# A change to a kernel

A Trainium2 kernel in raw Bass. Each change is traced through the code before it is run; then its result is given, and at the end why.

## The inputs

From the reference program:

~~~python
D_MODEL = 1024
BATCH = 1
SEQ = 512
DEPTH = 1
HG_HEADS = 4
HG_KDIM = 128
HG_VDIM = 128
HG_WIDTH = HG_HEADS * HG_VDIM
HG_FDIM = HG_HEADS * HG_KDIM
HG_CHUNK = 64
ATT_HEADS = 4
ATT_HEAD_DIM = 128
ATT_WIDTH = ATT_HEADS * ATT_HEAD_DIM
IDX_HEADS = 8
IDX_DIM = 64
INDEX_TOPK_MAX = 256
QUERY_BLOCK = 128
D_MIX = HG_WIDTH + ATT_WIDTH
ROPE_THETA = 500000.0
ROPE_FRACTION = 4
D_FF = -(-8 * D_MODEL // (3 * 256)) * 256
N_MOD = 6
EPS = 1e-6
IN_SIZES = (HG_FDIM, HG_FDIM, HG_WIDTH, HG_WIDTH,
            ATT_WIDTH, ATT_WIDTH, ATT_WIDTH,
            IDX_HEADS * IDX_DIM, IDX_DIM, IDX_HEADS)
D_IN = sum(IN_SIZES)
kernel_name = "hymba_hgrn2_dsa_block"
_drawn_inputs = setup_inputs
def setup_inputs(seed: int = 0) -> dict:
    key = jax.random.key(seed)
    ks = jax.random.split(key, 20)
    nrm = lambda k, shape, s: jax.random.normal(k, shape, jnp.float32) * s
    gain = lambda k, shape: 1.0 + 0.02 * jax.random.normal(k, shape, jnp.float32)
    x = nrm(ks[0], (BATCH, SEQ, D_MODEL), 1.0)
    c = nrm(ks[1], (BATCH, D_MODEL), 1.0)
    positions = (jnp.arange(SEQ, dtype=jnp.int32)[None, :]
                 + jax.random.randint(ks[2], (BATCH, 1), 0, 4096, dtype=jnp.int32))
    return {
        "x": x,
        "c": c,
        "positions": positions,
        "w_ada": nrm(ks[3], (DEPTH, D_MODEL, N_MOD * D_MODEL), 0.5 * D_MODEL ** -0.5),
        "b_ada": nrm(ks[4], (DEPTH, N_MOD * D_MODEL), 0.01),
        "norm_pre_mix": gain(ks[5], (DEPTH, D_MODEL)),
        "norm_post_mix": gain(ks[6], (DEPTH, D_MODEL)),
        "norm_pre_ffn": gain(ks[7], (DEPTH, D_MODEL)),
        "norm_post_ffn": gain(ks[8], (DEPTH, D_MODEL)),
        "w_in": nrm(ks[9], (DEPTH, D_MODEL, D_IN), D_MODEL ** -0.5),
        "hgrn_lower_bound": nrm(ks[10], (DEPTH + 1, HG_FDIM), 1.0),
        "hgrn_out_norm": gain(ks[11], (DEPTH, HG_WIDTH)),
        "idx_k_norm_w": gain(ks[12], (DEPTH, IDX_DIM)),
        "idx_k_norm_b": nrm(ks[13], (DEPTH, IDX_DIM), 0.02),
        "w_out": nrm(ks[14], (DEPTH, D_MIX, D_MODEL), D_MIX ** -0.5),
        "w_ffn_in": nrm(ks[15], (DEPTH, D_MODEL, 2 * D_FF), D_MODEL ** -0.5),
        "w_ffn_out": nrm(ks[16], (DEPTH, D_FF, D_MODEL), D_FF ** -0.5),
    }
def setup_inputs(seed=0):
    import zlib
    import numpy as np
    out = dict(_drawn_inputs(seed))
    spreads = {}
    factors = {'b_ada': 3.092,
     'norm_pre_mix': 4.832,
     'norm_post_mix': 8.0,
     'norm_pre_ffn': 22.583,
     'norm_post_ffn': 35.699,
     'hgrn_out_norm': 8.0,
     'idx_k_norm_w': 8.0,
     'idx_k_norm_b': 8.0}
    for name, (base, spread) in spreads.items():
        noise = np.random.default_rng([zlib.crc32(name.encode()), seed]).standard_normal(out[name].shape)
        drawn = base * np.exp(spread * noise) if base else spread * noise
        out[name] = __import__('jax').numpy.asarray(drawn.astype(out[name].dtype))
    for name, factor in factors.items():
        out[name] = (out[name] * factor).astype(out[name].dtype)
    return out
~~~

## The kernel

This version passes the check below. Parts that the changes do not touch are left out, as marked.

~~~python
from contextlib import ExitStack
import numpy as np
import concourse.bass as bass
from concourse import mybir
P = 128
D_MODEL = 1024
SEQ = 512
HG_HEADS = 4
ATT_HEADS = 4
HEAD = 128
IDX_HEADS = 8
IDX_DIM = 64
TOPK = min(256, SEQ // 4)
D_FF = -(-8 * D_MODEL // (3 * 256)) * 256
ROPE_THETA = 500000.0
EPS = 1e-6
KT = D_MODEL // P
TT = SEQ // P
FT = D_FF // P
COL_Q, COL_F, COL_I, COL_G = 0, 512, 1024, 1536
COL_AQ, COL_AK, COL_AV, COL_IQ, COL_IK = 2048, 2560, 3072, 3584, 4096
IK_COLS = IDX_DIM + IDX_HEADS
D_IN = COL_IK + IK_COLS
G_IDX, G_HG, G_ATT, G_OUT, G_FIN, G_FOUT = 0, 5, 21, 33, 41, 85
N_GROUPS = G_FOUT + FT
U_HG, U_ATT, U_OUT, U_FIN, U_FOUT = (1, 1, 1, 2), (5, 5, 5), (9, 9, 9, 6), (11, 11, 11, 8), (22, 22, 22, 19)
ADA_ON_VE, ADA_ON_POOL = (4, 6, 8, 10, 12, 14), (5, 7, 9, 11, 13)
START_ADA = 16
LEVELS = 10
ROUNDS = TOPK // 8
NEG = -1e30
TAKEN = -3e38
C_BADA, C_PRE_MIX, C_POST_MIX, C_PRE_FFN, C_POST_FFN, C_ONORM, C_LB = 0, 48, 56, 64, 72, 80, 84
N_PRM = 92
def build(nc, x, c, positions, w_ada, b_ada, norm_pre_mix, norm_post_mix, norm_pre_ffn, norm_post_ffn, w_in,
          hgrn_lower_bound, hgrn_out_norm, idx_k_norm_w, idx_k_norm_b, w_out, w_ffn_in, w_ffn_out, rope_const, out):
    f32, f32r, u32, i32 = mybir.dt.float32, mybir.dt.float32r, mybir.dt.uint32, mybir.dt.int32
    ALU, ACT = mybir.AluOpType, mybir.ActivationFunctionType
    ds = bass.ds
    ctx = ExitStack()
    with ctx:
        def sb(name, cols, dt=f32, parts=P):
            return ctx.enter_context(nc.sbuf_tensor(name, [parts, cols], dt))
        def sem(name):
            return ctx.enter_context(nc.semaphore(name))
        h_hi, h_lo = sb("h_hi", KT * SEQ, f32r), sb("h_lo", KT * SEQ, f32r)
        w_raw = [sb(f"w_raw{s}", 1024) for s in range(4)]
        w_hi = [sb(f"w_hi{s}", 1024, f32r) for s in range(4)]
        w_lo = [sb(f"w_lo{s}", 1024, f32r) for s in range(4)]
        mix = sb("mix", KT * SEQ)
        act = sb("act", FT * SEQ)
        res = sb("res", 5376)
        score = sb("score", 1152)
        bias = sb("bias", 1280)
        rope = sb("rope", 2048)
        adaw = [sb(f"adaw{s}", 1024) for s in range(2)]
        ada_part = sb("ada_part", 4 * P)
        gate_ffn = sb("gate_ffn", D_MODEL)
        masks = sb("masks", 7 * P)
        ident = sb("ident", P)
        ones = sb("ones", P)
        dup = sb("dup", P)
        swap_head = sb("swap_head", 32, parts=32)
        swap_idx = sb("swap_idx", P)
        prm_rows = sb("prm_rows", P)
        c_rows = sb("c_rows", P, parts=KT)
        prm = sb("prm", N_PRM)
        rc = sb("rc", 4)
        knorm = sb("knorm", 2)
        silu_c = sb("silu_c", KT)
        mod = sb("mod", 48)
        scale_mix, scale_ffn = sb("scale_mix", KT), sb("scale_ffn", KT)
        gate_cols = sb("gate_cols", 2 * KT)
        hg_par = sb("hg_par", 3 * HG_HEADS)
        hp, hp_out = sb("hp", 2), sb("hp_out", 1)
        lb_diff = sb("lb_diff", HG_HEADS)
        eps = sb("eps", 1)
        w_tok = sb("w_tok", IDX_HEADS * TT)
        ss, rstd = sb("ss", 16), sb("rstd", 8)
        top8 = sb("top8", 24)
        mx, nmx, rs, ri = sb("mx", TT), sb("nmx", TT), sb("rs", TT), sb("ri", TT)
        def part(t, at, n=SEQ):
            return t[:, at:at + n]
        f_, q_sig, q_raw, g_sig, g_raw, q_f, k_b, tot, i_t, i_tok, o_sq, o_rstd, o_n = (
            part(act, n * SEQ) for n in range(13))
        att_hg = act[:, 13 * SEQ:13 * SEQ + 2560]
        at_diag = att_hg.rearrange("p (c x) -> p c x", x=SEQ + P)[:, :, 0:P]
        xn = part(act, 0, TT * D_MODEL)
        h32 = [part(act, n) for n in (4096, 4608, 9728, 10752)]
        junk = part(act, 5120, 1024)
        y_tmp = [part(act, 6144), part(act, 6656)]
        diag = part(act, 0, 2048)
        ang = [part(act, 7168 + SEQ * n) for n in range(4)]
        pos_i = part(act, 9216)
        pos, turn_fix = part(act, 5120), part(act, 5632)
        f_w, g_w = part(act, 9216), part(act, 9728)
        xr = part(res, 0, TT * D_MODEL)
        iq = part(res, 0, 2048)
        ik, ikw, r_tmp = part(res, 2048), part(res, 2560), part(res, 3072)
        relu = [part(res, 3584), part(res, 4096)]
        r_tmp2 = part(res, 4608)
        pt = part(res, 0, 2048)
        aq, ak, av, av_tok = part(res, 2048), part(res, 2560), part(res, 3072), part(res, 3584)
        p_off = [4096, 4224, 4480, 4864]
        probs = [part(res, p_off[t], P * (t + 1)) for t in range(TT)]
        gate_mix = part(score, 0, 1024)
        s_off = [None, 0, 256, 640]
        b_off = [0, 128, 384, 768]
        sc_t = [None] + [part(score, s_off[t], P * (t + 1)) for t in range(1, TT)]
        bias_t = [part(bias, b_off[t], P * (t + 1)) for t in range(TT)]
        cos_h, sin_h, cos_i, sin_i = (part(rope, n * SEQ) for n in range(4))
        late_part = part(act, 3072)
        silu_g = [part(adaw[0], 0), part(adaw[0], SEQ)]
        start_slot = ([part(mix, n * 1024, 1024) for n in range(4)] +
                      [part(t, at, 1024) for t, at in ((adaw[0], 0), (adaw[1], 0), (act, 9728), (score, 0), (bias, P),
                                                       (res, 4096), (act, 6144), (gate_ffn, 0))])
        ps = [ctx.enter_context(nc.psum_tensor(f"ps{b}", [P, SEQ], f32)) for b in range(8)]
        const_step, consts = sem("const_step"), sem("consts")
        c_loaded, c_mm, masks_ok = sem("c_loaded"), sem("c_mm"), sem("masks_ok")
        prm_loaded, pos_loaded = sem("prm_loaded"), sem("pos_loaded")
        x_loaded = [sem(f"x_loaded{t}") for t in range(TT)]
        start_loaded = [sem(f"start_loaded{n}") for n in range(START_ADA)]
        x_again = sem("x_again")
        prm_mm, prm_ok, silu_ok, lbd_ok, lb_ok = (sem(n) for n in ("prm_mm", "prm_ok", "silu_ok", "lbd_ok", "lb_ok"))
        small = sem("small")
        ada_loaded = [sem(f"ada_loaded{s}") for s in range(2)]
        ada_used, mod_ok, scale_ok = sem("ada_used"), sem("mod_ok"), sem("scale_ok")
        ada_step, ada_sum = sem("ada_step"), sem("ada_sum")
        ada_start, ada_first, ada_late = sem("ada_start"), sem("ada_first"), sem("ada_late")
        w_loaded = [sem(f"w_loaded{s}") for s in range(4)]
        hi_ok, lo_ok, group_done = sem("hi_ok"), sem("lo_ok"), sem("group_done")
        acc_free = [sem(f"acc_free{b}") for b in range(2)]
        ang_step, sin_ok = sem("ang_step"), sem("sin_ok")
        ss_ok, ln_ok, rstd_ok, xn_ok = sem("ss_ok"), sem("ln_ok"), sem("rstd_ok"), sem("xn_ok")
        xt_mm, h32_even, h32_odd, hhi_ok, hlo_ok = (sem(n) for n in ("xt_mm", "h32_even", "h32_odd", "hhi_ok", "hlo_ok"))
        idx_raw, idx_swap, idx_t, idx_ok = sem("idx_raw"), sem("idx_swap"), sem("idx_t"), sem("idx_ok")
        ikm_mm, ikc_ok, iksq_ok, ikv_mm, ikln, ikr_ok = (sem(n) for n in (
            "ikm_mm", "ikc_ok", "iksq_ok", "ikv_mm", "ikln", "ikr_ok"))
        ikn_step, ikn_ok, ikd_mm, ik_ok, wt_mm, wt_ok = (sem(n) for n in (
            "ikn_step", "ikn_ok", "ikd_mm", "ik_ok", "wt_mm", "wt_ok"))
        sc_mm, sc_relu, sc_acc, causal_ok = sem("sc_mm"), sem("sc_relu"), sem("sc_acc"), sem("causal_ok")
        top_max, top_rep, bias_ok = sem("top_max"), sem("top_rep"), sem("bias_ok")
        f_sig, f_ok, hp_ok, q_ok, i_raw, iv_mm, iv_ok, g_ok = (sem(n) for n in (
            "f_sig", "f_ok", "hp_ok", "q_ok", "i_raw", "iv_mm", "iv_ok", "g_ok"))
        outer_out = sem("outer_out")
        lvl_ready, lvl_mm, lvl_out, tot_ok = sem("lvl_ready"), sem("lvl_mm"), sem("lvl_out"), sem("tot_ok")
        o_mm, osq_ok, oss_mm, oln_ok, ors_ok, on_ok, hg_out = (sem(n) for n in (
            "o_mm", "osq_ok", "oss_mm", "oln_ok", "ors_ok", "on_ok", "hg_out"))
        a_raw, a_swap, a_t, a_rope, v_mm, v_ok = (sem(n) for n in ("a_raw", "a_swap", "a_t", "a_rope", "v_mm", "v_ok"))
        lg_mm, lg_ok, nm_ok, exp_ok, ri_ok, p_ok, pt_mm, pt_ok, pv_mm, att_out = (sem(n) for n in (
            "lg_mm", "lg_ok", "nm_ok", "exp_ok", "ri_ok", "p_ok", "pt_mm", "pt_ok", "pv_mm", "att_out"))
        raw_taken, tile_done, yb_ok = sem("raw_taken"), sem("tile_done"), sem("yb_ok")
        gc_ok, diag_ok, gate_mm, gate_ok = sem("gc_ok"), sem("diag_ok"), sem("gate_mm"), sem("gate_ok")
        xs_hi, xs_ok = sem("xs_hi"), sem("xs_ok")
        ysq_ok, yln_ok, yrs_ok, yt_ok, res_ok = (sem(n) for n in ("ysq_ok", "yln_ok", "yrs_ok", "yt_ok", "res_ok"))
        silu_done, act_ok = [sem(f"silu_done{v}") for v in range(2)], [sem(f"act_ok{v}") for v in range(2)]
        stored = sem("stored")
        sp_waits, po_waits, ve_waits, te_waits = sem("sp_waits"), sem("po_waits"), sem("ve_waits"), sem("te_waits")
        block = ctx.enter_context(nc.Block())
        def idx_slot(n):
            return (n + 3) % 4, (1 if n == 4 else 0)
        @block.sync
        def _(sp):
            def wait_apart(s, value):
                sp.wait_ge(s, value)
                sp.sem_inc(sp_waits, 1)
            sp.dma_start(c_rows[:, :], c.rearrange("o (n p) -> (o n) p", p=P)).then_inc(c_loaded, 16)
            for t in range(TT):
                sp.dma_start(xr[:, t * D_MODEL:(t + 1) * D_MODEL], x[0, t * P:(t + 1) * P, :]).then_inc(x_loaded[t], 16)
            def ada_cols(col):
                return w_ada[0].rearrange("(k p) n -> p k n", p=P)[:, :, ds(col * P, P)]
            for n in range(START_ADA):
                if n == 4:
                    rows = [(C_BADA, b_ada, 48), (C_PRE_MIX, norm_pre_mix, 8), (C_POST_MIX, norm_post_mix, 8),
                            (C_PRE_FFN, norm_pre_ffn, 8), (C_POST_FFN, norm_post_ffn, 8), (C_ONORM, hgrn_out_norm, 4)]
                    for at, src, n in rows:
                        sp.dma_start(prm_rows[at:at + n, :], src.rearrange("o (n p) -> (o n) p", p=P)).then_inc(prm_loaded, 16)
                    sp.dma_start(prm_rows[C_LB:C_LB + 8, :],
                                 hgrn_lower_bound.rearrange("o (n p) -> (o n) p", p=P)).then_inc(prm_loaded, 16)
                    sp.dma_start(pos_i[:, :].bitcast(i32), positions.broadcast_to([P, SEQ])).then_inc(pos_loaded, 16)
                    sp.dma_start(rc[:, :], rope_const).then_inc(pos_loaded, 16)
                    sp.dma_start(knorm[0:IDX_DIM, 0:1], idx_k_norm_w.rearrange("o p -> p o")).then_inc(pos_loaded, 16)
                    sp.dma_start(knorm[0:IDX_DIM, 1:2], idx_k_norm_b.rearrange("o p -> p o")).then_inc(pos_loaded, 16)
                if n >= len(start_slot):
                    sp.wait_ge(ada_used, n - len(start_slot) + 1)
                sp.dma_start(start_slot[n % len(start_slot)].rearrange("p (k n) -> p k n", k=KT),
                             ada_cols(n)).then_inc(start_loaded[n], 16)
            def load_cols(src, col, n, slot):
                sp.dma_start(w_raw[slot][:, 0:KT * n].rearrange("p (k n) -> p k n", k=KT),
                             src[0].rearrange("(k p) n -> p k n", p=P)[:, :, ds(col, n)]).then_inc(w_loaded[slot], 16)
            def load_rows(src, k, slot):
                sp.dma_start(w_raw[slot][:, :], src[0][ds(k * P, P), :]).then_inc(w_loaded[slot], 16)
            for n in range(4):
                load_cols(w_in, COL_IQ + n * P, P, idx_slot(n)[0])
            sp.wait_ge(lo_ok, 1)
            load_cols(w_in, COL_IK, IK_COLS, 3)
            hg_cols = (COL_F, COL_Q, COL_I, COL_G)
            def load_hg(h, j):
                wait_apart(lo_ok, h * 4 + (j + 2))
                load_cols(w_in, h * P + hg_cols[j], P, j)
            def load_att(h, j):
                wait_apart(lo_ok, h * 3 + (19 + j))
                load_cols(w_in, h * P + (COL_AQ, COL_AK, COL_AV)[j], P, j)
            def load_out(k, free):
                wait_apart(lo_ok, free)
                load_rows(w_out, k, k % 4)
            def load_ada(col, c):
                sp.dma_start(adaw[c % 2][:, :].rearrange("p (k n) -> p k n", k=KT),
                             ada_cols(col)).then_inc(ada_loaded[c % 2], 16)
            def load_gates_ada(s, c):
                if isinstance(s, int) and s == 0 and c < 2:
                    sp.wait_ge(ada_used, START_ADA)
                else:
                    wait_apart(ada_step, s * 16 + (4 * c - 4))
                load_ada(s * 2 + ((16, 17, 40, 41)[c]), c)
            def load_norm_ada(h, pair):
                if isinstance(h, int) and h == 1 and pair == 0:
                    sp.wait_ge(ada_step, 16 * HG_HEADS + 16)
                else:
                    wait_apart(ada_late, h * 32 + (16 * pair - 32))
                for c in range(2):
                    load_ada(h * 4 + (24 + 2 * pair + c), c)
            def load_first_norm_ada(c):
                sp.wait_ge(ada_step, 16 * HG_HEADS + 4 * c - 4)
                load_ada(24 + c, c)
            for j in range(4):
                load_hg(0, j)
            load_gates_ada(0, 0)
            load_gates_ada(0, 1)
            load_hg(1, 0)
            load_hg(1, 1)
            with sp.Fori(0, 2) as s:
                load_hg(s + 1, 2)
                load_gates_ada(s, 2)
                load_hg(s + 1, 3)
                load_gates_ada(s, 3)
                load_hg(s + 2, 0)
                load_gates_ada(s + 1, 0)
                load_hg(s + 2, 1)
                load_gates_ada(s + 1, 1)
            load_hg(3, 2)
            load_gates_ada(2, 2)
            load_hg(3, 3)
            load_gates_ada(2, 3)
            load_att(0, 0)
            load_gates_ada(3, 0)
            load_att(0, 1)
            load_gates_ada(3, 1)
            load_att(0, 2)
            load_gates_ada(3, 2)
            load_gates_ada(3, 3)
            load_att(1, 0)
            load_first_norm_ada(0)
            load_att(1, 1)
            load_first_norm_ada(1)
            load_att(1, 2)
            load_first_norm_ada(2)
            load_att(2, 0)
            load_first_norm_ada(3)
            load_att(2, 1)
            load_norm_ada(1, 0)
            load_att(2, 2)
            load_norm_ada(1, 1)
            load_att(3, 0)
            load_norm_ada(2, 0)
            load_att(3, 1)
            load_att(3, 2)
            load_norm_ada(2, 1)
            load_out(0, 31)
            load_norm_ada(3, 0)
            load_out(1, 32)
            load_norm_ada(3, 1)
            load_out(2, 33)
            load_out(3, 33)
            load_out(4, 34)
            for k in range(5, KT):
                load_out(k, 30 + k)
            sp.wait_ge(att_out, ATT_HEADS)
            for t in range(TT):
                sp.dma_start(xr[:, t * D_MODEL:(t + 1) * D_MODEL], x[0, t * P:(t + 1) * P, :]).then_inc(x_again, 16)
            with sp.Fori(0, FT // 2) as i:
                for u, (tile, half) in enumerate(((0, 0), (0, 1), (1, 0), (1, 1))):
                    wait_apart(lo_ok, i * 4 + (G_FIN - 3 + u))
                    load_cols(w_ffn_in, i * 256 + (half * D_FF + tile * P), P, u)
            with sp.Fori(0, FT // 4) as i:
                for u in range(4):
                    wait_apart(lo_ok, i * 4 + (G_FOUT - 3 + u))
                    load_rows(w_ffn_out, i * 4 + u, u)
            for k in range(FT // 4 * 4, FT):
                sp.wait_ge(lo_ok, G_FOUT - 3 + k)
                load_rows(w_ffn_out, k, k % 4)
            for t in range(TT):
                sp.wait_ge(res_ok, 8 + 2 * (t + 1))
                sp.dma_start(out[0, t * P:(t + 1) * P, :], xr[:, t * D_MODEL:(t + 1) * D_MODEL]).then_inc(stored, 16)
            sp.wait_ge(stored, 16 * TT)
        @block.gpsimd
        def _(pool):
            steps = [0]
            def step(ins):
                steps[0] += 1
                ins.then_inc(const_step, 1)
                pool.wait_ge(const_step, steps[0])
            step(pool.memset(ones[:, :], 1.0))
            step(pool.memset(eps[:, :], EPS))
            step(pool.affine_select(out=ident[:, :], in_=ones[:, :], compare_op=ALU.is_equal, fill=0.0, base=0,
                                    pattern=[[-1, P]], channel_multiplier=1))
            for half in range(2):
                step(pool.tensor_copy(dup[0:IDX_DIM, half * IDX_DIM:(half + 1) * IDX_DIM],
                                      ident[0:IDX_DIM, 0:IDX_DIM]))
            step(pool.memset(swap_head[:, :], 0.0))
            for lo in range(2):
                step(pool.affine_select(out=swap_head[:, 16 * lo:16 * lo + 16], in_=swap_head[:, 16 * lo:16 * lo + 16],
                                        compare_op=ALU.not_equal, fill=1.0, base=0 if lo else -16,
                                        pattern=[[-1, 16]], channel_multiplier=1))
            step(pool.memset(swap_idx[:, :], 0.0))
            for lo in range(2):
                v = swap_idx[:, :].rearrange("p (b n) -> p b n", b=2)[:, :, 8 * lo:8 * lo + 8]
                step(pool.affine_select(out=v, in_=v, compare_op=ALU.not_equal, fill=1.0, base=0 if lo else -8,
                                        pattern=[[-IDX_DIM, 2], [-1, 8]], channel_multiplier=1))
            step(pool.memset(bias_t[0], 0.0))
            step(pool.affine_select(out=bias_t[0], in_=bias_t[0], compare_op=ALU.is_ge, fill=NEG, base=0,
                                    pattern=[[-1, P]], channel_multiplier=1))
            pool.memset(top8[:, :], 0.0).then_inc(consts, 1)
            def level_mask(n):
                h, nb = 1 << n, P >> (n + 1)
                m = masks[:, n * P:(n + 1) * P]
                v = m.rearrange("p (b two h) -> p b two h", b=nb, two=2)
                step(pool.memset(m, 1.0))
                step(pool.memset(v[:, :, 0, :], 0.0))
                step(pool.affine_select(out=m, in_=m, compare_op=ALU.is_ge, fill=0.0, base=0,
                                        pattern=[[-2 * h, nb], [0, 2 * h]], channel_multiplier=1))
                step(pool.affine_select(out=m, in_=m, compare_op=ALU.is_ge, fill=0.0, base=h - 1,
                                        pattern=[[2 * h, nb], [0, 2 * h]], channel_multiplier=-1))
            def split_lo(g, slot, n=1024):
                pool.wait_ge(hi_ok, g + 1)
                pool.tensor_tensor(w_lo[slot][:, 0:n], w_raw[slot][:, 0:n], w_hi[slot][:, 0:n].bitcast(f32),
                                   ALU.subtract).then_inc(lo_ok, 1)
            def wait_apart(s, value):
                pool.wait_ge(s, value)
                pool.sem_inc(po_waits, 1)
            def ada_column(s, c):
                wait_apart(ada_loaded[c % 2], s * 32 + (c // 2 * 16 + 16))
                if c == 0 and not (isinstance(s, int) and s == 0):
                    wait_apart(ada_sum, s)
                ada_product(adaw[c % 2], ada_part[:, c * P:(c + 1) * P], ada_step, s * 16 + 4 * c)
            def ada_product(w, dst, counter, done):
                pool.tensor_tensor(w[:, :].rearrange("p (k n) -> p k n", k=KT), w[:, :].rearrange("p (k n) -> p k n", k=KT),
                                   silu_c[:, :, None].to_broadcast([P, KT, P]), ALU.mult).then_inc(counter, 1)
                for n, half in enumerate((4 * P, 2 * P, P)):
                    wait_apart(counter, done + (n + 1))
                    pool.tensor_tensor(dst if half == P else w[:, 0:half], w[:, 0:half], w[:, half:2 * half],
                                       ALU.add).then_inc(counter, 1)
            pool.wait_ge(silu_ok, 1)
            for n, c in enumerate(ADA_ON_POOL):
                pool.wait_ge(start_loaded[c], 16)
                w = start_slot[c % len(start_slot)]
                ada_product(w, w[:, 0:P], ada_first, 4 * n)
            for n in range(5):
                split_lo(n, idx_slot(n)[0], KT * IK_COLS if n == 4 else 1024)
                if n in (1, 2):
                    for m in (range(0, 4), range(4, 7))[n - 1]:
                        level_mask(m)
            pool.sem_inc(masks_ok, 1)
            split_lo(G_HG, 0)
            split_lo(G_HG + 1, 1)
            def stage_hg(h):
                for j, slot in enumerate((2, 3, 0, 1)):
                    split_lo(h * 4 + (G_HG + 2 + j), slot)
                    ada_column(h, j)
            def stage_att(h):
                for j, slot in enumerate((2, 0, 1)):
                    split_lo(h * 3 + (G_ATT + 2 + j), slot)
            for j, slot in enumerate((2, 3, 0, 1)):
                split_lo(G_HG + 2 + j, slot)
            for c in range(4):
                ada_column(0, c)
            with pool.Fori(1, HG_HEADS) as h:
                stage_hg(h)
            for j, slot in enumerate((2, 0, 1)):
                split_lo(G_ATT + 2 + j, slot)
                ada_column(HG_HEADS, j)
            ada_column(HG_HEADS, 3)
            with pool.Fori(1, ATT_HEADS) as h:
                stage_att(h)
            def split_x_lo(k):
                pool.wait_ge(xs_hi, k + 1)
                part_k = slice(k * SEQ, (k + 1) * SEQ)
                pool.tensor_tensor(h_lo[:, part_k], mix[:, part_k], h_hi[:, part_k].bitcast(f32),
                                   ALU.subtract).then_inc(xs_ok, 1)
# ... lines 390 to 404 left out
        def _(sc):
            def split_hi(slot, use, free, n=1024):
                sc.wait_ge(w_loaded[slot], use * 16 + 16)
                if free is not None:
                    sc.wait_ge(group_done, free)
                sc.activation(w_hi[slot][:, 0:n], w_raw[slot][:, 0:n], ACT.Copy).then_inc(hi_ok, 1)
# ... lines 411 to 428 left out
            def norm_hi(seen, shift_at, scale_cols):
                for k in range(0, KT, 2):
                    n = KT * seen + k
                    sc.wait_ge(xt_mm, n + 2)
                    if k >= 4:
                        sc.wait_ge(hlo_ok, n - 2)
                    sc.activation(h32[(k + 1) % 4], ps[k + 1][:, :], ACT.Identity, scale=scale_cols[:, k + 1:k + 2],
                                  bias=mod[:, shift_at + k + 1:shift_at + k + 2]).then_inc(h32_odd, 1)
                    sc.wait_ge(h32_even, n // 2 + 1)
                    sc.activation(h_hi[:, k * SEQ:(k + 1) * SEQ], h32[k % 4], ACT.Copy).then_inc(hhi_ok, 1)
                    sc.wait_ge(h32_odd, n // 2 + 1)
                    sc.activation(h_hi[:, (k + 1) * SEQ:(k + 2) * SEQ], h32[(k + 1) % 4], ACT.Copy).then_inc(hhi_ok, 1)
# ... lines 441 to 444 left out
            def sines(n):
                sc.wait_ge(ang_step, (12, 14, 25, 27)[n])
                sc.activation((cos_i, sin_i, cos_h, sin_h)[n], ang[(2, 3, 0, 1)[n]], ACT.Sin).then_inc(sin_ok, 1)
# ... lines 448 to 451 left out
            for n in range(5):
                rows = IK_COLS if n == 4 else P
                sc.wait_ge(group_done, n + 1)
                sc.activation(ikw[0:rows, :] if n == 4 else iq[:, n * SEQ:(n + 1) * SEQ], ps[n % 2][0:rows, :],
                              ACT.Copy).then_inc(acc_free[n % 2], 1)
                if n < 3:
# ... lines 458 to 465 left out
            sc.wait_ge(ikc_ok, 1)
            sc.activation(relu[0][0:IDX_DIM, :], r_tmp[0:IDX_DIM, :], ACT.Square).then_inc(iksq_ok, 1)
            sc.wait_ge(ikv_mm, 1)
            sc.activation(relu[1][0:IDX_DIM, :], ps[6][0:IDX_DIM, :], ACT.Ln, scale=1.0 / IDX_DIM,
                          bias=eps[0:IDX_DIM, :]).then_inc(ikln, 1)
            sc.wait_ge(ikln, 1)
            sc.activation(relu[1][0:IDX_DIM, :], relu[1][0:IDX_DIM, :], ACT.Exp, scale=-0.5).then_inc(ikr_ok, 1)
            def hg_f(hh):
                sc.wait_ge(group_done, hh * 4 + (G_HG + 1))
                if not (isinstance(hh, int) and hh == 0):
                    sc.wait_ge(raw_taken, hh)
                sc.activation(f_, ps[1][:, :], ACT.Sigmoid).then_inc(f_sig, 1)
                split_hi(2, hh + U_HG[2], hh * 4 + 4)
            def hg_q(hh):
                sc.wait_ge(group_done, hh * 4 + (G_HG + 2))
                sc.activation(q_sig, ps[0][:, :], ACT.Sigmoid)
                sc.activation(q_raw, ps[0][:, :], ACT.Copy).then_inc(q_ok, 1)
                split_hi(3, hh + U_HG[3], hh * 4 + 5)
            def hg_i(hh):
                sc.wait_ge(group_done, hh * 4 + (G_HG + 3))
                sc.activation(i_t, ps[1][:, :], ACT.Copy).then_inc(i_raw, 1)
                split_hi(0, hh + (U_HG[0] + 1), hh * 4 + 6)
            def hg_g(hh):
                sc.wait_ge(group_done, hh * 4 + (G_HG + 4))
                sc.activation(g_sig, ps[0][:, :], ACT.Sigmoid)
                sc.activation(g_raw, ps[0][:, :], ACT.Copy).then_inc(g_ok, 1)
                split_hi(1, hh + (U_HG[1] + 1), hh * 4 + 7)
            def outer_levels(h):
                sc.wait_ge(lvl_mm, h * LEVELS + 9)
                sc.activation(att_hg[:, P:2 * P], ps[2][:, 0:P], ACT.Copy)
                sc.activation(att_hg[:, 2 * SEQ + 3 * P:3 * SEQ], ps[2][:, P:2 * P], ACT.Copy).then_inc(outer_out, 1)
                sc.wait_ge(lvl_mm, h * LEVELS + 10)
                sc.activation(att_hg[:, 0:2 * SEQ].rearrange("p (c t) -> p c t", c=2)[:, :, 2 * P:4 * P],
                              ps[3][:, :].rearrange("p (c t) -> p c t", c=2), ACT.Copy).then_inc(outer_out, 1)
            def att_raw(h, js=(0, 1, 2)):
                for j, dst in ((j, (aq, ak, av)[j]) for j in js):
                    sc.wait_ge(group_done, h * 3 + (G_ATT + j + 1))
                    sc.activation(dst, ps[(1, 0, 1)[j]][:, :], ACT.Copy).then_inc(a_raw, 1)
                    if j == 0:
                        split_hi(2, h + U_ATT[2], h * 3 + 21)
                    else:
                        split_hi(j - 1, h + (U_ATT[j - 1] + 1), h * 3 + (G_ATT + j))
# ... lines 508 to 529 left out
            sc.activation(w_tok[:, :], ps[7][:, 0:IDX_HEADS * TT], ACT.Copy,
                          scale=float(IDX_HEADS ** -0.5 * IDX_DIM ** -0.5)).then_inc(wt_ok, 1)
            sc.activation(hg_par[:, :].rearrange("p (h n) -> p h n", n=3)[:, :, 1], lb_diff[:, :],
                          ACT.Sigmoid).then_inc(lb_ok, 1)
# ... lines 534 to 551 left out
            def split_x_hi(k):
                sc.activation(h_hi[:, k * SEQ:(k + 1) * SEQ], mix[:, k * SEQ:(k + 1) * SEQ], ACT.Copy).then_inc(xs_hi, 1)
# ... lines 554 to 556 left out
                def put_pt(t):
                    sc.wait_ge(pt_mm, h * 4 + (t + 1))
                    sc.activation(pt.rearrange("p (s t) -> p s t", s=TT)[:, 0:t + 1, t * P:(t + 1) * P],
                                  ps[4 + t % 2][:, 0:P * (t + 1)].rearrange("p (s t) -> p s t", s=t + 1),
                                  ACT.Copy).then_inc(pt_ok, 1)
# ... lines 562 to 640 left out
        def _(ve):
            V = nc.vector
            def wait_apart(s, value):
                ve.wait_ge(s, value)
                ve.sem_inc(ve_waits, 1)
# ... lines 646 to 650 left out
            def astep(ins):
                steps[0] += 1
                ins.then_inc(ang_step, 1)
                ve.wait_ge(ang_step, steps[0])
            def norm_rows(seen, t):
                ve.wait_ge(rstd_ok, TT * seen + t + 1)
                V.tensor_scalar(xn[:, t * D_MODEL:(t + 1) * D_MODEL], xr[:, t * D_MODEL:(t + 1) * D_MODEL],
                                rstd[:, t:t + 1], None, ALU.mult).then_inc(xn_ok, 1)
            for t in range(TT):
                norm_rows(0, t)
            def angles(kind, second_half):
                a, turns = ang[2 * kind + 1], ang[2 * kind]
                if not second_half:
                    astep(V.tensor_scalar(a, pos, rc[:, 2 * kind:2 * kind + 1], None, ALU.mult))
                    astep(V.tensor_scalar(turns, a, float(1 / two_pi), None, ALU.mult))
                    astep(V.tensor_scalar(turns, turns, float(1.5 * 2 ** 23), None, ALU.add))
# ... lines 667 to 673 left out
                astep(V.tensor_scalar(turns, turns, 3.1415925, -3.1415925, ALU.min, ALU.max))
                astep(V.tensor_scalar(a, a, rc[:, 2 * kind + 1:2 * kind + 2], None, ALU.mult))
                astep(V.tensor_scalar(a, a, 3.1415925, -3.1415925, ALU.min, ALU.max))
            ve.wait_ge(consts, 1)
            def norm_features(seen, shift_at, scale_cols):
                def lo(k):
                    ve.wait_ge(hhi_ok, KT * seen + k + 1)
                    V.tensor_tensor(h_lo[:, k * SEQ:(k + 1) * SEQ], h32[k % 4],
                                    h_hi[:, k * SEQ:(k + 1) * SEQ].bitcast(f32), ALU.subtract).then_inc(hlo_ok, 1)
# ... lines 683 to 694 left out
            def ada_pair(cols, dsts, counter, done):
                for k in range(KT):
                    for n, (w, dst) in enumerate(zip(cols, dsts)):
                        ck = silu_c[:, k:k + 1]
                        if k == 0:
                            ins = V.tensor_scalar(dst, w[:, 0:P], ck, None, ALU.mult)
                        else:
                            wait_apart(counter, done + (2 * k + n - 1))
                            ins = V.scalar_tensor_tensor(out=dst, in0=w[:, k * P:(k + 1) * P], scalar=ck, in1=dst,
                                                         op0=ALU.mult, op1=ALU.add)
                        ins.then_inc(counter, 1)
            ve.wait_ge(silu_ok, 1)
            for n in range(0, len(ADA_ON_VE), 2):
                pair = ADA_ON_VE[n:n + 2]
                for c in pair:
                    ve.wait_ge(start_loaded[c], 16)
# ... lines 711 to 725 left out
            norm_features(0, 0, scale_mix)
            ve.wait_ge(pos_loaded, 64)
            astep(V.tensor_copy(pos, pos_i[:, :].bitcast(i32)))
            angles(1, False)
            angles(1, True)
            ve.wait_ge(sin_ok, 2)
            def rotate(dst, partner, cos, sin, n, t1, t2):
                V.tensor_tensor(t1, dst, cos, ALU.mult)
                V.tensor_tensor(t2, partner, sin, ALU.mult).then_inc(idx_t, 1)
                ve.wait_ge(idx_t, n + 1)
                V.tensor_tensor(dst, t1, t2, ALU.add).then_inc(idx_ok, 1)
            for n in range(4):
# ... lines 738 to 741 left out
                if n < 2:
                    angles(0, n == 1)
            kd = slice(0, IDX_DIM)
            ve.wait_ge(ikm_mm, 1)
            ve.wait_ge(idx_ok, 4)
            V.scalar_tensor_tensor(out=r_tmp[kd, :], in0=ps[6][kd, :], scalar=-1.0 / IDX_DIM, in1=ikw[kd, :],
                                   op0=ALU.mult, op1=ALU.add).then_inc(ikc_ok, 1)
            ve.wait_ge(ikr_ok, 1)
            ve.wait_ge(ikc_ok, 1)
            V.tensor_tensor(r_tmp[kd, :], r_tmp[kd, :], relu[1][kd, :], ALU.mult).then_inc(ikn_step, 1)
            ve.wait_ge(ikn_step, 1)
            V.tensor_scalar(r_tmp[kd, :], r_tmp[kd, :], knorm[kd, 0:1], knorm[kd, 1:2], ALU.mult,
                            ALU.add).then_inc(ikn_ok, 1)
            ve.wait_ge(idx_swap, 5)
# ... lines 756 to 779 left out
            def head_tail(h):
                V.tensor_copy(hp_out[:, :], hg_par[:, ds(h * 3 + 2, 1)]).then_inc(hp_ok, 1)
                ve.wait_ge(ors_ok, h + 1)
                V.tensor_tensor(o_n, ps[7][:, :], o_rstd, ALU.mult).then_inc(on_ok, 1)
                ve.wait_ge(on_ok, h + 1)
                ve.wait_ge(hp_ok, h * 2 + (2 if isinstance(h, int) and h == HG_HEADS - 1 else 3))
                V.scalar_tensor_tensor(out=mix[:, ds(h * SEQ, SEQ)], in0=o_n, scalar=hp_out[:, :], in1=g_w,
                                       op0=ALU.mult, op1=ALU.mult).then_inc(hg_out, 1)
                ve.wait_ge(hg_out, h + 1)
            def hg_body(h):
                def find_eight(n):
                    t = n % 3 + 1
                    if not (isinstance(h, int) and h == 0 and n < 3):
                        wait_apart(top_rep, h * 12 + (n - 2))
                    V.max(top8[:, 8 * (t - 1):8 * t], sc_t[t]).then_inc(top_max, 1)
                def take_eight(n):
                    t = n % 3 + 1
                    wait_apart(top_max, h * 12 + (n + 1))
                    V.match_replace(out=sc_t[t], in_to_replace=top8[:, 8 * (t - 1):8 * t], in_values=sc_t[t],
                                    imm_value=TAKEN).then_inc(top_rep, 1)
# ... lines 800 to 808 left out
                t_off = 0
                src = f_w
                for st in range(LEVELS):
                    half = 0 if st == 0 else 1 << (st - 1)
# ... lines 813 to 815 left out
                    elif st < LEVELS - 1:
                        nb = SEQ // (2 * half)
                        qv = q_f.rearrange("p (b two h) -> p b two h", two=2, h=half)
                        kv = k_b.rearrange("p (b two h) -> p b two h", two=2, h=half)
                        tv = src.rearrange("p (b two) -> p b two", two=2)
                        if st > 1:
                            ve.wait_ge(tot_ok, h * 8 + (st - 1))
# ... lines 823 to 827 left out
                        V.tensor_tensor(nxt, tv[:, :, 0], tv[:, :, 1], ALU.mult).then_inc(tot_ok, 1)
                        src, t_off = nxt, t_off + nb
                    rounds = ((0,), (), (1,), (2, 3), (4,), (5, 6), (7,), (8, 9), (10,), (11,))[st]
                    for n in rounds:
# ... lines 832 to 856 left out
            def adaln_set(h):
                ve.wait_ge(ada_sum, h + (HG_HEADS + 1))
                V.tensor_tensor(mod[:, ds(h * 4 + 24, 4)], ps[5][:, 0:4], prm[:, ds(h * 4 + 24, 4)],
                                ALU.add).then_inc(mod_ok, 1)
            def late_ada(h, pair):
                for c in range(2):
                    wait_apart(ada_loaded[c], h * 32 + (HG_HEADS * 32 + 16 * pair + 16))
                ada_pair([adaw[c] for c in range(2)], [late_part[:, (2 * pair + c) * P:(2 * pair + c + 1) * P]
                                                       for c in range(2)], ada_late, h * 32 + (16 * pair - 32))
# ... lines 866 to 883 left out
                def normalise(t):
                    ve.wait_ge(exp_ok, h * 4 + (t + 1))
                    V.reciprocal(ri[:, t:t + 1], rs[:, t:t + 1]).then_inc(ri_ok, 1)
                    ve.wait_ge(ri_ok, h * 4 + (t + 1))
                    V.tensor_scalar(probs[t], probs[t], ri[:, t:t + 1], None, ALU.mult).then_inc(p_ok, 1)
# ... lines 889 to 952 left out
            def split_act(k, slot):
                at = slice(slot * SEQ, (slot + 1) * SEQ)
                ve.wait_ge(group_done, k + (G_FOUT - 3))
                V.tensor_copy(h_hi[:, at], act[:, ds(k * SEQ, SEQ)]).then_inc(xs_hi, 1)
                ve.wait_ge(xs_hi, k + (KT + 1))
                V.tensor_tensor(h_lo[:, at], act[:, ds(k * SEQ, SEQ)], h_hi[:, at].bitcast(f32),
                                ALU.subtract).then_inc(xs_ok, 1)
            for v in range(2):
# ... lines 961 to 970 left out
        def _(te):
            mm = nc.tensor.matmul
            def feature_step(k, slot, bank, rows=P):
                wh = w_hi[slot][:, k * rows:(k + 1) * rows]
                wl = w_lo[slot][:, k * rows:(k + 1) * rows]
                hh, hl = h_hi[:, k * SEQ:(k + 1) * SEQ], h_lo[:, k * SEQ:(k + 1) * SEQ]
                for n, (a, b) in enumerate(((wh, hh), (wh, hl), (wl, hh))):
                    last = mm(ps[bank][0:rows, :], a, b, start=(k == 0 and n == 0), stop=(k == KT - 1 and n == 2))
                if k == KT - 1:
                    last.then_inc(group_done, 1)
            def feature_group(g, slot, bank, rows=P, h_count=None):
                te.wait_ge(lo_ok, g + 1)
                for k in range(KT):
                    if h_count is not None:
                        te.wait_ge(hlo_ok, h_count + k + 1)
                    feature_step(k, slot, bank, rows)
            def row_tile(slot, x_slot, t, first=False, last_one=False):
                at = x_slot * SEQ + t * P
                xh, xl = h_hi[:, at:at + P], h_lo[:, at:at + P]
                for b in range(2):
                    wh, wl = (w[slot][:, b * SEQ:(b + 1) * SEQ] for w in (w_hi, w_lo))
                    for n, (a, w) in enumerate(((xh, wh), (xh, wl), (xl, wh))):
                        last = mm(ps[2 * t + b][:, :], a, w, start=(first and n == 0), stop=(last_one and n == 2))
                return last
            def row_group(g, slot, x_slot, count, first=False):
                te.wait_ge(lo_ok, g + 1)
                te.wait_ge(xs_ok, count)
                for t in range(TT):
                    last = row_tile(slot, x_slot, t, first)
                last.then_inc(group_done, 1)
            def last_rows(g0, slots, x_slots, count):
                for t in range(TT):
                    for n in range(4):
                        if t == 0:
                            te.wait_ge(lo_ok, g0 + n + 1)
                            te.wait_ge(xs_ok, count + n + 1)
                        last = row_tile(slots[n], x_slots[n], t, last_one=(n == 3))
                        if t == TT - 1:
                            last.then_inc(group_done, 1)
                        elif n == 3:
                            last.then_inc(tile_done, 1)
# ... lines 1012 to 1015 left out
            def transpose_tile(k, t):
                return nc.tensor.transpose(ps[k][:, t * P:(t + 1) * P],
                                           xn[:, t * D_MODEL + k * P:t * D_MODEL + (k + 1) * P], ident[:, :])
            own = [n for n in range(START_ADA) if n not in ADA_ON_VE and n not in ADA_ON_POOL]
            for i, n in enumerate(own + sorted(ADA_ON_VE + ADA_ON_POOL)):
                if i == len(own) - 1:
                    te.wait_ge(prm_loaded, 16 * 7)
                    nc.tensor.transpose(ps[7][:, START_ADA:START_ADA + N_PRM], prm_rows[0:N_PRM, :],
                                        ident[0:N_PRM, 0:N_PRM]).then_inc(prm_mm, 1)
                    te.wait_ge(xn_ok, TT)
# ... lines 1026 to 1029 left out
                if i >= len(own):
                    if n in ADA_ON_VE:
                        te.wait_ge(ada_start, (ADA_ON_VE.index(n) // 2 + 1) * 2 * KT)
                    else:
                        te.wait_ge(ada_first, (ADA_ON_POOL.index(n) + 1) * 4)
                    mm(ps[7][:, n:n + 1], start_slot[n % len(start_slot)][:, 0:P], ones[:, 0:1], start=True,
                       stop=True).then_inc(ada_used, 1)
# ... lines 1037 to 1046 left out
            def idx_partner(n):
                te.wait_ge(acc_free[n % 2], n // 2 + 1)
                if n:
                    te.wait_ge(idx_ok, n)
                mm(ps[6][:, :], swap_idx[:, :], iq[:, n * SEQ:(n + 1) * SEQ], start=True,
                   stop=True).then_inc(idx_swap, 1)
# ... lines 1053 to 1058 left out
            def hg_project(hh, start, end):
                for j, k in ((s // KT, s % KT) for s in range(start, end)):
                    if k == 0:
                        te.wait_ge(lo_ok, hh * 4 + (G_HG + j + 1))
                        if j >= 2:
                            te.wait_ge((f_sig, q_ok)[j - 2], hh + 1)
                        elif isinstance(hh, int) and hh == 0:
                            te.wait_ge(acc_free[1 - j], 2 + j)
                        else:
                            te.wait_ge((i_raw, g_ok)[j], hh)
                    feature_step(k, j, 1 - j % 2)
            def att_project(h, start, end):
                for j, k in ((s // KT, s % KT) for s in range(start, end)):
                    if k == 0:
                        te.wait_ge(lo_ok, h * 3 + (G_ATT + j + 1))
                        if isinstance(h, int) and h == 0:
                            te.wait_ge((i_raw, g_ok, a_raw)[j], (HG_HEADS, HG_HEADS, 1)[j])
                        elif j != 1:
                            te.wait_ge(a_raw, h * 3 + j // 2)
                    feature_step(k, j, 1 - j % 2)
            def ada_sums(src):
                for c in range(4):
                    last = mm(ps[5][:, c:c + 1], src[:, c * P:(c + 1) * P], ones[:, 0:1], start=True, stop=True)
                last.then_inc(ada_sum, 1)
            kd = slice(0, IDX_DIM)
            te.wait_ge(acc_free[0], 3)
            for t in range(TT):
                last = mm(ps[7][:, t * IDX_HEADS:(t + 1) * IDX_HEADS], ikw[IDX_DIM:IK_COLS, t * P:(t + 1) * P],
                          ident[IDX_DIM:IK_COLS, IDX_DIM:IK_COLS], start=True, stop=True)
            last.then_inc(wt_mm, 1)
            te.wait_ge(idx_ok, 4)
# ... lines 1090 to 1103 left out
            for t in range(1, TT):
                for h in range(IDX_HEADS):
                    rows = slice(IDX_DIM * (h % 2), IDX_DIM * (h % 2) + IDX_DIM)
                    if n >= 4:
                        te.wait_ge(sc_relu, n - 3)
                    mm(ps[2 + n % 4][:, 0:P * (t + 1)], iq[rows, (h // 2) * SEQ + t * P:(h // 2) * SEQ + (t + 1) * P],
                       ik[rows, 0:P * (t + 1)], start=True, stop=True).then_inc(sc_mm, 1)
                    n += 1
            te.wait_ge(sc_relu, 24)
# ... lines 1113 to 1131 left out
                def project(n):
                    if last_head:
                        att_project(0, n * 24 // 32, (n + 3 if n < 27 else n + 2) * 24 // 32)
                    else:
                        hg_project(h + 1, n, n + 3 if n < 27 else n + 2)
# ... lines 1137 to 1167 left out
            def att_body(h, first, last):
                def partner(n, src):
                    te.wait_ge(a_raw, h * 3 + (n + 1))
                    if n:
                        te.wait_ge(a_rope, h * 2 + n)
                    te.sem_inc(te_waits, 1)
                    mm(ps[6][0:32, :], swap_head[:, :], src[0:32, :], start=True, stop=True).then_inc(a_swap, 1)
                def logits(t):
                    if t >= 2:
                        te.wait_ge(lg_ok, h * 4 + (t - 1))
                    mm(ps[2 + t % 2][:, 0:P * (t + 1)], aq[:, t * P:(t + 1) * P], ak[:, 0:P * (t + 1)], start=True,
                       stop=True).then_inc(lg_mm, 1)
                def fill(start, end):
                    if not last:
                        att_project(h + 1, start, end)
                def out_fill(k):
                    if last:
                        te.wait_ge(lo_ok, G_OUT + k + 1)
                        te.wait_ge(xs_ok, k + 1)
                        row_tile(k, k, 0, first=(k == 0))
# ... lines 1188 to 1253 left out
            def fin_pass(i, first):
                for u in range(4):
                    if not first:
                        te.wait_ge(act_ok[u // 2], i)
                    feature_group(i * 4 + (G_FIN + u), u, u, h_count=KT if first and u == 0 else None)
# ... lines 1259 to 1272 left out
_INS = ["x", "c", "positions", "w_ada", "b_ada", "norm_pre_mix", "norm_post_mix", "norm_pre_ffn", "norm_post_ffn",
        "w_in", "hgrn_lower_bound", "hgrn_out_norm", "idx_k_norm_w", "idx_k_norm_b", "w_out", "w_ffn_in", "w_ffn_out"]
def rope_constants():
    rc = np.zeros((P, 4), np.float32)
    rc[:, 1] = rc[:, 3] = 1.0
    for at, dim in ((0, HEAD), (2, IDX_DIM)):
        half = dim // 8
        freq = (np.float32(ROPE_THETA) ** (-np.arange(half, dtype=np.float32) / np.float32(half))).astype(np.float32)
        for start in range(0, P, dim):
            for j in range(half):
                rc[start + j, at:at + 2] = freq[j], -1.0
                rc[start + half + j, at:at + 2] = freq[j], 1.0
    return rc
def kernel(**inputs):
    import concourse.bacc as bacc
# ... lines 1288 to 1290 left out
    given = {n: np.ascontiguousarray(inputs[n]) for n in _INS}
    given["rope_const"] = rope_constants()
    for name, a in given.items():
        arrays[f"in_{name}"] = a
        args.append(nc.dram_tensor(f"in_{name}", a.shape, mybir.dt.from_np(a.dtype), kind="ExternalInput").ap())
    out = nc.dram_tensor("out_0", (1, SEQ, D_MODEL), mybir.dt.float32, kind="ExternalOutput").ap()
# ... lines 1297 to 1300 left out
~~~

## The check

Each version is built for the chip and then run in the instruction-level simulator with its race detector on. The run must end, and the outputs must be finite and agree with the reference within bounds. A version can fail by a data race, a semaphore race, a deadlock, NaN or inf, wrong values, a read of memory that it has not written, or a refusal by the build. The simulator fills memory that was never written with NaN and refuses most reads of bytes that still belong to an earlier tile.

## Change 1, to the kernel above

~~~diff
--- before.py
+++ after.py
@@ -24,7 +24,7 @@
 G_IDX, G_HG, G_ATT, G_OUT, G_FIN, G_FOUT = 0, 5, 21, 33, 41, 85
 N_GROUPS = G_FOUT + FT
 U_HG, U_ATT, U_OUT, U_FIN, U_FOUT = (1, 1, 1, 2), (5, 5, 5), (9, 9, 9, 6), (11, 11, 11, 8), (22, 22, 22, 19)
-ADA_ON_VE, ADA_ON_POOL = (4, 6, 8, 10, 12, 14), (5, 7, 9, 11, 13)
+ADA_ON_VE, ADA_ON_POOL = (4, 6, 7, 9, 10, 12, 14, 15), (5, 8, 11)
 START_ADA = 16
 LEVELS = 10
 ROUNDS = TOPK // 8
@@ -170,21 +170,21 @@
             def ada_cols(col):
                 return w_ada[0].rearrange("(k p) n -> p k n", p=P)[:, :, ds(col * P, P)]
             for n in range(START_ADA):
-                if n == 4:
+                if n == 8:
                     rows = [(C_BADA, b_ada, 48), (C_PRE_MIX, norm_pre_mix, 8), (C_POST_MIX, norm_post_mix, 8),
                             (C_PRE_FFN, norm_pre_ffn, 8), (C_POST_FFN, norm_post_ffn, 8), (C_ONORM, hgrn_out_norm, 4)]
                     for at, src, n in rows:
                         sp.dma_start(prm_rows[at:at + n, :], src.rearrange("o (n p) -> (o n) p", p=P)).then_inc(prm_loaded, 16)
                     sp.dma_start(prm_rows[C_LB:C_LB + 8, :],
                                  hgrn_lower_bound.rearrange("o (n p) -> (o n) p", p=P)).then_inc(prm_loaded, 16)
-                    sp.dma_start(pos_i[:, :].bitcast(i32), positions.broadcast_to([P, SEQ])).then_inc(pos_loaded, 16)
-                    sp.dma_start(rc[:, :], rope_const).then_inc(pos_loaded, 16)
-                    sp.dma_start(knorm[0:IDX_DIM, 0:1], idx_k_norm_w.rearrange("o p -> p o")).then_inc(pos_loaded, 16)
-                    sp.dma_start(knorm[0:IDX_DIM, 1:2], idx_k_norm_b.rearrange("o p -> p o")).then_inc(pos_loaded, 16)
                 if n >= len(start_slot):
                     sp.wait_ge(ada_used, n - len(start_slot) + 1)
                 sp.dma_start(start_slot[n % len(start_slot)].rearrange("p (k n) -> p k n", k=KT),
                              ada_cols(n)).then_inc(start_loaded[n], 16)
+            sp.dma_start(pos_i[:, :].bitcast(i32), positions.broadcast_to([P, SEQ])).then_inc(pos_loaded, 16)
+            sp.dma_start(rc[:, :], rope_const).then_inc(pos_loaded, 16)
+            sp.dma_start(knorm[0:IDX_DIM, 0:1], idx_k_norm_w.rearrange("o p -> p o")).then_inc(pos_loaded, 16)
+            sp.dma_start(knorm[0:IDX_DIM, 1:2], idx_k_norm_b.rearrange("o p -> p o")).then_inc(pos_loaded, 16)
             def load_cols(src, col, n, slot):
                 sp.dma_start(w_raw[slot][:, 0:KT * n].rearrange("p (k n) -> p k n", k=KT),
                              src[0].rearrange("(k p) n -> p k n", p=P)[:, :, ds(col, n)]).then_inc(w_loaded[slot], 16)
~~~

### Trace

1. Hunks in the diff's order.
 - Constants: `ADA_ON_VE` becomes (4, 6, 7, 9, 10, 12, 14, 15) and `ADA_ON_POOL` becomes (5, 8, 11). This touches `start_slot`, `start_loaded`, `ada_start`, `ada_first`, `ada_used` and the tensor queue's order.
 - SP start loop: the parameter block moves from `if n == 4` to `if n == 8`. It touches `prm_rows`, `prm_loaded` and the loop name `n`.
 - SP tail: the four `pos_loaded` loads move behind the loop. They touch `pos_i`, `rc` and `knorm`.

2. Split of the columns. `own` was 0, 1, 2, 3, 15 and is now 0, 1, 2, 3, 13. The vector list pairs as (4,6), (7,9), (10,12), (14,15), so its even length suits `ADA_ON_VE[n:n + 2]`. The tensor queue waits for `(ADA_ON_VE.index(n) // 2 + 1) * 2 * KT`, which is 16 for 4 and 6, up to 64 for 14 and 15; `ada_pair` makes 16 increments per pair. For Pool, each `ada_product` makes 4 increments and the waits are 4, 8, 12. The counts agree. The `done` argument that the vector queue passes to `ada_pair` is in lines left out.

3. Slot reuse. With 12 slots, loads 12 to 15 wait for `ada_used` 1 to 4. Could column 13, now in `own`, block itself? Its load waits for 2, and the matmuls of columns 0 and 1 come earlier in `own`. Load 15 waits for 4, met by column 3, also ahead of 13. These waits can be met in this order.

4. Position loads. `ve.wait_ge(pos_loaded, 64)` still has four loads of 16 ahead of it. `pos_i` is `act` 9216 to 9727, and slot 6 begins at 9728, so the two regions do not overlap. SP reaches these loads once load 15 has been issued, which step 3 allows if the earlier loads are correct. The printed `norm_features(0, ...)` stands ahead of the position wait.

5. The parameter block by hand. Inside it runs `for at, src, n in rows:`. This rebinds the outer `n`: 48, 8, 8, 8, 8, 4. The last row is `(C_ONORM, hgrn_out_norm, 4)`. Does the rest of the iteration still see 8? No line restores it; it sees `n = 4`. Under the old condition `n == 4` the value left behind happened to be 4, so the column load was right.

6. Trips of the SP loop now:
 - n = 0 to 7: columns 0 to 7 into slots 0 to 7, `start_loaded[0..7]` += 16.
 - n = 8: after the rows, `n` is 4. The test `n >= len(start_slot)` is 4 >= 12, false. The load writes `start_slot[4]`, which is `adaw[0]`, from `ada_cols(4)`, and increments `start_loaded[4]` again.
 - n = 9 to 15: the iterator rebinds `n`, so these columns are normal.
 So column 8 is never loaded, `start_loaded[8]` stays 0, and `start_loaded[4]` reaches 32.

7. What guards the second write to `adaw[0]`? SP issues column 4, then 5, 6, 7, seven parameter rows, and the repeated column 4, with no wait anywhere between. The Trainium skill's DMA page says that two DMAs through the same engine or queue are not ordered in their writes; only a completion wait orders them. Both transfers cover all 1024 columns of `adaw[0]`, so the two writes are unordered.

8. The reader of that slot: the vector queue does `ve.wait_ge(start_loaded[c], 16)` for c = 4 and 6, then `ada_pair` reads `w[:, k * P:(k + 1) * P]` over k = 0 to 7. The value 16 is reached by the first load and does not cover the second, so the second write can land during those reads. The threshold can also be met by a mix of both loads' increments, a semaphore race beside the data race. The bytes are the same values, which leaves the ordering fault in place.

9. The missing column: Pool takes column 5, then `pool.wait_ge(start_loaded[8], 16)` with a semaphore that nothing increments. Pool stops before the `split_lo` calls, `lo_ok` stays at 0, and SP's `sp.wait_ge(lo_ok, 1)` follows. The tensor queue waits for `ada_first` 8 at column 8. That hang is certain, if the run gets that far.

10. Ranking, as a forecast. The duplicated write is issued while the start loads are streaming, and its conflict with the first write and with the vector reads is unordered on every schedule. The hang shows only once all queues have run dry. With the detector on, the data race on `adaw[0]` is expected first; the hang on `start_loaded[8]` is the close second, and the semaphore race third.

Verdict before the run: it fails with a data race (chance of passing: 2 in 100).

### Result

The version failed with a data race.

~~~text
RaceCondition: Single-core race (core 0)
WRITE(adaw0) without proper synchronization with prior op WRITE(adaw0) that updates start_loaded4 to 16, but this WRITE only waited on start_loaded4 >= 0. Both are SDMA packets (numbered per (queue, engine) ring, over the whole run, in the order their producers registered them): prior is packets on HWDGE queue of SP (qSPDynamicHW) engines 0,1,2,3,4,5,6,7,8,9,10,11,12,13,14,15 (#9 on engine 0); current is packets on HWDGE queue of SP (qSPDynamicHW) engines 0,1,2,3,4,5,6,7,8,9,10,11,12,13,14,15 (#20 on engine 0): same ring (engine 0), but no packet from #9 up to (not including) #20 carries DMB o [cut]
Prior Instruction I-61 :  SP DMACopy out=[dt.float32@adaw0_set:[[1024, 128], [128, 8], [1, 128]]] in=[dt.float32@in_w_ada_set+512:[[6144, 128], [786432, 8], [1, 128]]] queue=qSPDynamicHW mode=Copy oob_is_err=True cce_op=AluOpType.bypass single_packet=False ant_dge_precooked=True  update:S[start_loaded4]+=16
Current Instruction I-72 :  SP DMACopy out=[dt.float32@adaw0_set:[[1024, 128], [128, 8], [1, 128]]] in=[dt.float32@in_w_ada_set+512:[[6144, 128], [786432, 8], [1, 128]]] queue=qSPDynamicHW mode=Copy oob_is_err=True cce_op=AluOpType.bypass single_packet=False ant_dge_precooked=True  update:S[start_loaded4]+=16
~~~

## Trying a fix

Steps 5 to 7 found this. I-61 is column 4's load; I-72 is the trip for column 8, issued as `ada_cols(4)` (offset 512) into `adaw0`, incrementing `start_loaded4` again. The rows loop needs its own length name, so that the trip keeps `n = 8`.

~~~diff
--- before.py
+++ after.py
@@ -174,6 +174,6 @@
                     rows = [(C_BADA, b_ada, 48), (C_PRE_MIX, norm_pre_mix, 8), (C_POST_MIX, norm_post_mix, 8),
                             (C_PRE_FFN, norm_pre_ffn, 8), (C_POST_FFN, norm_post_ffn, 8), (C_ONORM, hgrn_out_norm, 4)]
-                    for at, src, n in rows:
-                        sp.dma_start(prm_rows[at:at + n, :], src.rearrange("o (n p) -> (o n) p", p=P)).then_inc(prm_loaded, 16)
+                    for at, src, height in rows:
+                        sp.dma_start(prm_rows[at:at + height, :], src.rearrange("o (n p) -> (o n) p", p=P)).then_inc(prm_loaded, 16)
                     sp.dma_start(prm_rows[C_LB:C_LB + 8, :],
                                  hgrn_lower_bound.rearrange("o (n p) -> (o n) p", p=P)).then_inc(prm_loaded, 16)
~~~

With `height` the ninth trip loads column 8 into slot 8 and raises `start_loaded[8]` to 16, so both the duplicate write and Pool's missing signal disappear. `prm_loaded` still totals 112, and loads 12 to 15 wait for columns 0 to 3. The new column split was never run to its end; the left-out vector lines that pass `done` and finish `mod` carry the remaining risk. That risk looks small, since the printed counts agree. Chance of passing: 89 in 100.

The patched version passed the check.

The pass confirms that column 8 now reaches its own slot and semaphore and that the new split's counts, `ada_pair`'s left-out `done` among them, hold in the simulator; the patched version was not run on a chip. The rename cures the fault, adds no wait and gives up no part of the change. The three hunks ran together, so none is proven alone. No printed line shows another place to mend.

## Why change 1 failed

The Trainium skill's DMA page gives the deciding rule: one ring does not order two DMAs' writes; the completion semaphore does. Before the change only a coincidence, `n == 4` and a last row of length 4, protected these lines.

A chip would hang at Pool's wait for column 8 (not run). The racing bytes are equal, but a late second write could put raw weights where the tensor queue reads sums (inferred; `dsts` is left out).

The trace in hindsight. Steps 5 to 7 decided it, and they hold. The recounts of step 2 hold too: five `own` columns, 16 increments for each vector pair, 4 for each Pool column. The result bears out step 10's ranking of the race over the hang. The hang of step 9 and the read overlap and mixed count of step 8 were not run; the patched version has none of them, since column 4 is loaded once and column 8 raises its own semaphore. Step 2 left the `done` argument of `ada_pair` open; the patched version's pass in the simulator speaks for it there.

To carry over. When a block with an inner loop moves to another trip of an outer loop, check whether the inner loop rebinds the outer loop's name, and work out which slot, column and semaphore the rest of that trip then uses.
